# A change to a kernel

A Trainium2 kernel in raw Bass. Each change is traced through the code before it is run; then its result is given, and at the end why.

## The inputs

From the reference program:

~~~python
D_MODEL = 1024
BATCH = 1
SEQ = 256
DEPTH = 1
CONV_DIM = 512
CONV_WIDTH = 3
NSA_HEADS = 8
NSA_KV_GROUPS = 2
NSA_HPG = NSA_HEADS // NSA_KV_GROUPS
NSA_HEAD_DIM = 64
NSA_DIM = NSA_HEADS * NSA_HEAD_DIM
CMP_LEN = 32
CMP_STRIDE = 16
CMP_HIDDEN = 256
SLC_LEN = 64
SLC_TOPN = 8
SLC_FORCE_BONUS = 1e6
WINDOW = 512
NSA_QBLOCK = 64
GDN_HEADS = 4
GDN_HEAD_DIM = 128
GDN_DIM = GDN_HEADS * GDN_HEAD_DIM
GDN_CONV = 4
GDN_CHUNK = 64
N_BRANCH = 3
BRANCH_DIM = 512
IN_SPLITS = (3 * CONV_DIM, NSA_DIM, 6 * NSA_KV_GROUPS * NSA_HEAD_DIM, 3 * NSA_HEADS, 3 * GDN_DIM, GDN_DIM, GDN_HEADS, GDN_HEADS)
D_IN = 3 * CONV_DIM + NSA_DIM + 6 * NSA_KV_GROUPS * NSA_HEAD_DIM + 3 * NSA_HEADS + 4 * GDN_DIM + 2 * GDN_HEADS
MOE_GROUPS = 4
EXPERTS_PER_GROUP = 8
N_EXPERTS = MOE_GROUPS * EXPERTS_PER_GROUP
TOPK_IN_GROUP = 2
EXPERT_FF = 512
MOE_BLOCK = 256
RMS_EPS = 1e-6
NEG_INF = -1e30
DEPTH_2 = 2
CHUNK = 64
Q_BLOCK = 128
N_MIXERS = 2
EPS = 1e-6
MLA_HEADS = 16
MLA_NOPE = 64
def setup_inputs(seed=0):
    out = dict(first_inputs(seed))
    for name, value in second_inputs(seed + 1).items():
        if name != "x":
            out[name + "_2"] = value
    return out
def setup_inputs(seed=0):
    import zlib
    import numpy as np
    out = dict(_drawn_inputs(seed))
    spreads = {}
    factors = {'nsa_qk_gain': 6.034,
     'cmp_pe': 8.0,
     'gdn_out_gain': 4.513,
     'b_gate': 8.0,
     'b_router_group': 5.425,
     'b_router_expert': 4.423,
     'mla_q_norm_2': 8.0,
     'mla_kv_norm_2': 4.15,
     'ssm_conv_b_2': 15.08,
     'ssm_d_2': 10.47,
     'ssm_norm_2': 3.048}
    for name, (base, spread) in spreads.items():
        noise = np.random.default_rng([zlib.crc32(name.encode()), seed]).standard_normal(out[name].shape)
        drawn = base * np.exp(spread * noise) if base else spread * noise
        out[name] = __import__('jax').numpy.asarray(drawn.astype(out[name].dtype))
    for name, factor in factors.items():
        out[name] = (out[name] * factor).astype(out[name].dtype)
    return out
~~~

## The kernel

This version passes the check below. Parts that the changes do not touch are left out, as marked.

~~~python
import math
from contextlib import ExitStack, nullcontext
import concourse.bass as bass
import numpy as np
from concourse import mybir
F32 = mybir.dt.float32
F32R = mybir.dt.float32r
U32 = mybir.dt.uint32
I32 = mybir.dt.int32
ALU = mybir.AluOpType
MUL, ADD, SUB, MIN, MAX, POW = ALU.mult, ALU.add, ALU.subtract, ALU.min, ALU.max, ALU.pow
ACT = mybir.ActivationFunctionType
AX = mybir.AxisListType
P = 128
T = 256
NT = T // P
# ... lines 17 to 20 left out
PARTS, PART = 4, 1024
EPS = 1e-6
BIG = 1e30
class Signal:
    def __init__(self, sem):
        self.sem, self.n, self.now, self.table, self.total = sem, 0, {}, None, 1
    def up(self, *name, by=1):
        self.n += by
        if name:
            self.now[name] = self.n
        return self.sem, by
    def of(self, *name):
        return self.sem, 1 if self.table is None else self.table[name]
    def last(self):
        return self.sem, self.n
    def end(self):
        return self.sem, self.total
# ... lines 38 to 53 left out
    def take(self, p, *use):
        while self.turn % 4 in self.held:
            self.turn += 1
        b = self.turn % 4
        self.turn += 1
        if self.holds[b] is not None and self.table is not None:
            for sem, value in self.emptied[self.holds[b]]:
                p.wait_ge(sem, value)
        self.holds[b], self.place[use] = use, b
        return self.pairs[b]
# ... lines 64 to 69 left out
    def of(self, *use):
        return self.pairs[self.table[use] if self.table else 0]
    def empty(self, signal, *use):
        self.now.setdefault(use, []).append(signal.last())
# ... lines 74 to 110 left out
    def empty(self, signal, u):
        if u >= 0:
            self.now[u] = signal.last()
class Split:
# ... lines 115 to 127 left out
    def end(self, unit):
        return self.first[unit] + self.count[unit]
# ... lines 130 to 143 left out
    def make_lo(self, v, upto):
        while self.lo_n < upto:
            n = self.lo_n
            unit, view, _, last = self.parts[n]
            src = view(self.ring.slot(unit))
            hi, lo = self.buffers(n, src.shape)
            v.wait_ge(self.hi_made.sem, n + 1)
            v.tensor_tensor(lo, src, hi.bitcast(F32), SUB).then_inc(*self.lo_made.up())
            if last:
                self.ring.empty(self.lo_made, unit)
            self.lo_n += 1
    def take(self, p, n):
        unit, view, _, _ = self.parts[n]
        p.wait_ge(self.lo_made.sem, n + 1)
        return self.buffers(n, view(self.ring.slot(unit)).shape)
    def multiplied(self, unit):
        return self.used.sem, self.end(unit)
# ... lines 161 to 175 left out
def finished(e, *stages):
    for st in stages:
        for s in st.signals:
            if s.total:
                e.wait_ge(*s.end())
# ... lines 181 to 188 left out
def rows(w, k0=0, k1=None):
# ... lines 190 to 211 left out
ADA_PAIRS = 6144 // 1024
# ... lines 213 to 219 left out
        self.name, self.n_exp, self.F, self.three, self.cap, self.most_over = name, n_exp, F, three, cap, most_over
# ... lines 221 to 225 left out
        self.moe, self.st, self.banks, self.ring, self.split, self.in_rows = moe, st, banks, ring, split, in_rows
# ... lines 227 to 231 left out
def block(nc, A, out):
# ... lines 233 to 237 left out
    names = ("start", "ada", "mix", "gdn", "nsa", "merge", "proj", "moe1", "moe1_over", "mla", "ffn", "ssm", "ssm_out", "moe2",
             "moe2_over", "last")
    S = {name: Stage(name, semaphore) for name in names}
# ... lines 241 to 248 left out
    banks = Banks([psum[:, n, :] for n in range(4)])
# ... lines 250 to 255 left out
    split = Split(ring, w_hi, w_lo, semaphore, "w")
# ... lines 257 to 271 left out
    gains = sb("gains", [P, 4, 64])
# ... lines 273 to 340 left out
    kv = sb("kv", [P, NT, 768], where=ns)
# ... lines 342 to 346 left out
    nqT = hT[0:64, :, :]
    nkT = sb("nkT", [64, 4, T], where=ns)
    dup = sb("dup", [P, 4, NT, P], where=ns)
    kcT = sb("kcT", [P, 4, T], where=ns)
    fl = sb("fl", [P, 2, 16, 32], where=ns)
    nsa_s2 = sb("nsa_s2", [P, 4, T], where=ns)
    h1, h2 = (nsa_s2[:, n, 0:P] for n in range(2))
    h1T = sb("h1T", [P, 4, 32], where=ns)
# ... lines 355 to 362 left out
    nsa_pT = [dup[:, :, :, :].rearrange("p a t c -> p (a t) c"),
              kcT[:, :, :].rearrange("p a t -> p (a t)").rearrange("p (n c) -> p n c", n=8)]
# ... lines 365 to 442 left out
    mla_mx, mla_den = (gains[:, n, 0:32].rearrange("p (n h) -> p n h", h=4) for n in range(2))
# ... lines 444 to 496 left out
    unit = {}
    def columns_unit(name, w, c0, n, views=None):
        unit[name] = ring.add(lambda e: rows(w[:, c0:c0 + n]), w.shape[0] // P * n)
        if views:
            split.add(unit[name], views)
    def ada_units(layer, n0, n1):
        for c in range(2 * n0, 2 * n1):
            columns_unit(("ada", layer, c), A["ada_w_2"][layer], 512 * c, 512)
    for n, c0 in enumerate((0, 512, 1024)):
        columns_unit(("conv", n), w_in, c0, 512, feature_parts())
    for n, c0 in enumerate((O_GQ, O_GQ + 512, O_GQ + 1024, O_GZ)):
        columns_unit(("gdn", n), w_in, c0, 512, feature_parts())
    def gate_unit(r, half):
        columns_unit(("gate", r, half), w_gate, 1024 * r + 512 * half, 512, row_parts(512))
    def branch_unit(r, half):
        columns_unit(("branch", r, half), w_branch[r], 512 * half, 512, row_parts(512, 4))
    gate_unit(0, 0)
    ada_units(0, 0, 3)
# ... lines 515 to 529 stand in the diff
    branch_unit(1, 0)
    branch_unit(1, 1)
    for half in range(2):
        columns_unit(("out", half), w_out, 512 * half, 512, row_parts(512))
# ... lines 534 to 541 left out
        for k0 in range(0, M.n_k, 4):
# ... lines 543 to 568 left out
    ada_units(1, 0, 1)
# ... lines 570 to 572 left out
    ada_units(1, 1, ADA_PAIRS)
    for half in range(2):
        mla_out_unit(half)
    ff_chunks = [min(512, 2816 - c0) // P for c0 in range(0, 2816, 512)]
# ... lines 577 to 581 left out
    for name, g in (("b", 0), ("c", 0), ("x", 0), ("z", 0), ("x", 1), ("z", 1), ("x", 2), ("z", 2), ("x", 3), ("z", 3)):
        c0 = {"z": 512 * g, "x": 2048 + 512 * g, "b": 4096, "c": 4608}[name]
        columns_unit(("ssm", name, g), ssm_in, c0, 512, row_parts(512) if name == "z" else feature_parts())
# ... lines 585 to 589 left out
    split_ends = (split.end(unit["out", 1]), split.end(unit["ssm_out", 3]), len(split.parts))
# ... lines 591 to 599 left out
    def norm_act(a, st, xn, ss):
        a.activation(xn[:, 0, :], x[:, 0, :], ACT.Square, scale=1.0 / 32, accum_out=ss[:, 0:1]).then_inc(*st.act.up("mean"))
    def norm_rows_act(a, st, xn, ss, by_rows=False):
        a.wait_ge(*st.pool.of("rstd"))
        a.activation(*norm_rows(xn, 1, by_rows), ACT.Copy, scale=ss[:, 1:2]).then_inc(*st.act.up("xn"))
# ... lines 605 to 615 left out
    def rsqrt_pool(g, st, dst, scale, *name):
        settle(g, g.tensor_scalar(dst, dst, scale, EPS, MUL, ADD), st.pool)
        r, n = dst.shape[0], dst.shape[-1]
        g.tensor_tensor(dst, dst, exponent[0:r, 0, 0:n] if len(dst.shape) == 2 else exponent[0:r, :, 0:n], POW).then_inc(*st.pool.up(*name))
    def norm_dve(v, st, xn, ss, gain, shift, h, by_rows=False, beside=None):
# ... lines 621 to 624 left out
        for k4 in (0, 4):
            v.wait_ge(*st.pe.of("hT", k4))
            ps = banks.of(st.name, "hT", k4)
            for k in range(2):
                src = ps[:, k * T:(k + 1) * T]
                if shift is None:
                    ins = v.tensor_scalar(hT[:, k4 + k, :], src, gain(k4 + k), None, MUL)
                else:
                    ins = v.tensor_scalar(hT[:, k4 + k, :], src, gain(k4 + k), shift(k4 + k), MUL, ADD)
# ... lines 634 to 650 left out
    def norm_turned_act(a, st, h, gain, shift):
        for k4 in (0, 4):
            a.wait_ge(*st.pe.of("hT", k4))
            ps = banks.of(st.name, "hT", k4)
            for k in (2, 3):
                a.activation(hT[:, k4 + k, :], ps[:, k * T:(k + 1) * T], ACT.Identity if shift else ACT.Copy, scale=gain(k4 + k),
# ... lines 657 to 663 left out
        ps = banks.take(p, "unit", u)
# ... lines 665 to 672 left out
    def by_token_pe(p, u, h, outs, first=0, kt=KD, more=None, k_first=0, ready=None):
        k0 = first
        for n in range(split.first[u], split.end(u)):
# ... lines 676 to 691 left out
    def by_halves_pe(p, u, h, outs, done, first, kt, k_first=0):
        parts = [split.take(p, n) for n in range(split.first[u], split.end(u))]
# ... lines 694 to 703 left out
    def transposes(p, ps, jobs):
        for n, src in enumerate(jobs):
            r, c = src.shape[0], src.shape[1]
            ins = p.transpose(ps[0:c, n * P:n * P + r], src, ident[0:r, 0:r])
        return ins
# ... lines 709 to 749 left out
    def start_sync(s):
# ... lines 751 to 765 left out
        load(gains[:, :, :].rearrange("p a b -> p (a b)"),
# ... lines 767 to 782 left out
    def start_pe(p):
        st = S["start"]
        p.wait_ge(*consts.of("ident"))
        p.wait_ge(*staged_loaded.end())
        ps = banks.take(p, "start", "cols")
# ... lines 788 to 790 left out
    def start_dve(v):
        st = S["start"]
        v.wait_ge(*staged_loaded.end())
        v.wait_ge(*consts.of("ident"))
        v.wait_ge(*st.pe.of("cols"))
        ps = banks.of("start", "cols")
# ... lines 797 to 801 left out
        st = S["mix"]
# ... lines 803 to 808 left out
    def mix_act(a):
        st = S["mix"]
        cap = split_ends[0]
        a.wait_ge(*staged_loaded.end())
# ... lines 813 to 847 left out
    def mix_dve(v):
        st = S["mix"]
        d = st.dve
        cap = split_ends[0]
# ... lines 852 to 856 left out
        for n in range(3):
            split.make_lo(v, split.end(unit["conv", n]) + PARTS)
# ... lines 859 to 861 left out
        ps = banks.of("unit", u).rearrange("p (f t) -> p f t", f=4)
# ... lines 863 to 867 left out
        for n in range(3):
            split.make_lo(v, min(split.end(unit["gdn", n]) + PARTS, cap))
# ... lines 870 to 876 left out
        split.make_lo(v, min(split.end(unit["gdn", 3]) + PARTS, cap))
    def ada_pe(p, layer, n):
        st = S["ada"]
        p.wait_ge(*S["start"].act.of("cond"))
        ps = banks.take(p, "ada", layer, n)
        pair = [unit["ada", layer, 2 * n + half] for half in range(2)]
        w = [ring.slot(u).rearrange("p (k n) -> p k n", k=KD) for u in pair]
        for u in pair:
            p.wait_ge(*ring.loaded(u))
        for k in range(KD):
            for quarter in range(4):
                c0 = 256 * (quarter % 2)
                ins = p.matmul(ps[32 * quarter:32 * quarter + 32, 0:256], cond[:, k:k + 1].to_broadcast([P, 32]),
                               w[quarter // 2][:, k, c0:c0 + 256], start=k == 0, stop=k == KD - 1)
        ins.then_inc(*st.pe.up("ada", layer, n))
        for u in pair:
            ring.empty(st.pe, u)
    def ada_act(a, layer, n):
        st = S["ada"]
        a.wait_ge(*st.pe.of("ada", layer, n))
        if n:
            a.wait_ge(*st.pe.of("ada_turned", layer, n - 1))
        a.copy(ada_row[:, 0:256], banks.of("ada", layer, n)[:, 0:256]).then_inc(*st.act.up("ada", layer, n))
        banks.empty(st.act, "ada", layer, n)
    def ada_turn_pe(p, layer, n):
        st = S["ada"]
        p.wait_ge(*st.act.of("ada", layer, n))
        ps = banks.take(p, "ada_turned", layer, n)
        for f in range(2):
            ins = product(p, ps[:, 4 * f:4 * f + 4], [(ada_row[:, f * P:(f + 1) * P], ident[:, 0:P:32])])
        ins.then_inc(*st.pe.up("ada_turned", layer, n))
    def ada_turn_dve(v, layer, n):
        st = S["ada"]
        v.wait_ge(*st.pe.of("ada_turned", layer, n))
        c0 = 48 * layer + 8 * n
        v.tensor_copy(mod_all[:, c0:c0 + 8].rearrange("p (g f) -> p f g", f=2),
                      banks.of("ada_turned", layer, n)[:, 0:8].rearrange("p (f g) -> p f g", f=2)).then_inc(*st.dve.up())
        banks.empty(st.dve, "ada_turned", layer, n)
# ... lines 915 to 918 left out
    def merge_step_pe(p, r, step):
        half, n, u, part = merge_part(r, step)
        if n == 0 or n == 4:
            if n == 0:
                sums_let_go(r, half)
            banks.take(p, "unit", u)
            banks.hold("unit", u)
        ps = banks.held_by("unit", u)
        hi, lo = split.take(p, part)
        h, k0, kt = (h_mix, 2 * n, KD) if n < 4 else (ys_, 2 * n - 8, 4)
        if n == 4:
            p.wait_ge(*branch_made(r))
        for t in range(NT):
            o = ps[:, t * 512:(t + 1) * 512]
            for k in range(2):
                ins = split_product(p, o, tiles(h, k0 + k, slice(t * P, (t + 1) * P)), (hi[:, k, :], lo[:, k, :]),
                                    k0 + k == 0, k0 + k == kt - 1 and n > 3)
            if n == 3:
                row = 2 * r + half
                ins = p.matmul(o, ident[0:6, row:row + 1].to_broadcast([6, P]), rows512[:, :], start=False, stop=True)
        ins.then_inc(*split.used.up())
        if r != 1 and n == 5:
            banks.let_go("unit", unit["gate", r, half])
        if r == 1 and step in (7, 4):
            banks.let_go("unit", unit["gate", 1, 0 if step == 7 else 1])
# ... lines 944 to 947 left out
    def branch_made(r):
        if r == 1:
            return S["nsa"].dve.of("ys")
        return S["mix"].dve.of("ys") if r == 0 else S["merge"].dve.of("ys", r)
    def merge_step_act(a, r, step):
        half, n, u, part = merge_part(r, step)
        if n == 4 and r != 1:
            gate_act(a, r, half)
        split.make_hi(a, min(part + PARTS, split_ends[0]))
    def gate_act(a, r, half):
        st = S["merge"]
# ... lines 959 to 964 left out
        a.activation(sg[:, :, :], halves_of(banks.of("unit", u)), ACT.Sigmoid).then_inc(*st.act.up("sg", r, half))
        banks.empty(st.act, "unit", u)
    def merge_step_dve(v, r, step):
        half, n, u, part = merge_part(r, step)
        if n == 0 and half and r != 1:
            merge_dve(v, r, half - 1)
        split.make_lo(v, min(part + PARTS, split_ends[0]))
    def merge_dve(v, r, half):
        st = S["merge"]
# ... lines 974 to 996 left out
    def merge_beside_pe(p, n):
        for r, step in beside_steps(n):
            merge_step_pe(p, r, step)
    def merge_beside_act(a, n):
        for r, step in beside_steps(n):
            if (r, step) == (1, 6):
                gate_act(a, 1, 0)
            merge_step_act(a, r, step)
        if n == 13:
            gate_act(a, 1, 1)
    def merge_beside_dve(v, n):
        for r, step in beside_steps(n):
            if (r, step) == (1, 0):
                merge_dve(v, 2, 1)
            merge_step_dve(v, r, step)
# ... lines 1012 to 1016 left out
        st = S["mix"]
# ... lines 1018 to 1037 left out
    def gdn_pe(p):
        st = S["gdn"]
        e = st.pe
        finished(p, S["mix"])
        p.wait_ge(*small.end())
        ps = banks.take(p, "thin")
# ... lines 1044 to 1046 left out
        ada_pe(p, 0, 0)
# ... lines 1048 to 1054 left out
        ada_turn_pe(p, 0, 0)
        ada_pe(p, 0, 1)
        p.wait_ge(*st.dve.of("g"))
        ps = banks.take(p, "sums")
        product(p, ps[:, 0:8], [(upper[:, :], g8)])
        product(p, ps[:, 8:16], [(ones[:, :], g8)]).then_inc(*e.up("sums"))
        ps = banks.take(p, "rows")
# ... lines 1062 to 1064 left out
        ada_turn_pe(p, 0, 1)
        p.wait_ge(*st.dve.of("qk"))
        ps = banks.take(p, "kk")
# ... lines 1068 to 1070 left out
        ps = banks.take(p, "kq")
# ... lines 1072 to 1074 left out
        ada_pe(p, 0, 2)
        p.wait_ge(*st.dve.of("L"))
        ps = banks.take(p, "LT")
        transposes(p, ps, [L[:, n, :] for n in range(8)]).then_inc(*e.up("LT"))
        ps = banks.take(p, "k")
        transposes(p, ps, [kT(n % 4, n // 4) for n in range(8)]).then_inc(*e.up("k"))
        ps = banks.take(p, "v")
        transposes(p, ps, [qkvT[:, 8 + n % 4, (n // 4) * P:(n // 4 + 1) * P] for n in range(8)]).then_inc(*e.up("v"))
        p.wait_ge(*st.dve.of("XT", 0))
        ps = banks.take(p, "X")
        transposes(p, ps, [XT[:, n, :] for n in range(8)]).then_inc(*e.up("X"))
        for lv in range(1, 7):
# ... lines 1087 to 1095 left out
            merge_step_pe(p, 0, 2 * lv - 2)
# ... lines 1097 to 1105 left out
            merge_step_pe(p, 0, 2 * lv - 1)
            if lv == 1:
                ada_turn_pe(p, 0, 2)
        p.wait_ge(*st.dve.of("XT", 6))
        ps = banks.take(p, "U")
# ... lines 1111 to 1113 left out
        ps = banks.take(p, "WT")
# ... lines 1115 to 1118 left out
        ps = banks.take(p, "ST")
# ... lines 1120 to 1123 left out
        ps = banks.take(p, "WS")
# ... lines 1125 to 1128 left out
        ins.then_inc(*e.up("WS"))
        p.wait_ge(*st.dve.of("U"))
        ps = banks.take(p, "AU")
# ... lines 1132 to 1137 stand in the diff
    def gdn_act(a):
        st = S["gdn"]
        e = st.act
        finished(a, S["mix"])
        a.wait_ge(*small.end())
# ... lines 1143 to 1146 left out
        ada_act(a, 0, 0)
        a.activation(beta[:, :, :], thin[:, :, 24:28], ACT.Sigmoid).then_inc(*e.up("beta"))
        a.activation(gates[:, :, :], thin[:, :, 0:24], ACT.Sigmoid).then_inc(*e.up("gates"))
# ... lines 1150 to 1156 left out
        for half in range(2):
            a.wait_ge(*e.of("ln", half))
            a.activation(rs[:, 4 * half:4 * half + 4, :], rs[:, 4 * half:4 * half + 4, :], ACT.Exp, scale=-0.5).then_inc(*e.up("rs", half))
        ada_act(a, 0, 1)
# ... lines 1161 to 1166 left out
        ada_act(a, 0, 2)
# ... lines 1168 to 1173 left out
        for lv in range(1, 7):
# ... lines 1175 to 1177 left out
            merge_step_act(a, 0, 2 * lv - 2)
            merge_step_act(a, 0, 2 * lv - 1)
# ... lines 1180 to 1182 left out
        a.wait_ge(*st.pe.of("WT"))
        a.copy(LT[:, 0:4, :], banks.of("WT")[:, 0:512].rearrange("p (n c) -> p n c", n=4)).then_inc(*e.up("WT"))
        banks.empty(e, "WT")
# ... lines 1186 to 1191 stand in the diff
        v.wait_ge(*st.act.of("ea"))
        for t in range(NT):
            settle(v, v.tensor_tensor(g_[:, t, :], thin[:, t, 28:32], gdn_ab[:, 4:8], ADD), d)
# ... lines 1195 to 1201 left out
        ada_turn_dve(v, 0, 0)
# ... lines 1203 to 1211 left out
        ada_turn_dve(v, 0, 1)
# ... lines 1213 to 1225 left out
        ps = eight(banks.of("k"))
# ... lines 1227 to 1235 left out
        for lv in range(1, 7):
# ... lines 1237 to 1239 left out
            if lv > 1:
                gdn_newton(v, lv - 1)
                if lv == 2:
                    ada_turn_dve(v, 0, 2)
            merge_step_dve(v, 0, 2 * lv - 2)
            merge_step_dve(v, 0, 2 * lv - 1)
# ... lines 1246 to 1267 left out
        st = S["gdn"]
# ... lines 1269 to 1275 left out
    def attention_pe(p, st, s, pT, jobs, beside=None):
# ... lines 1277 to 1306 left out
    def attention_act(a, st, s, pT, mx, den, scale, jobs, beside=None):
        for n in range(len(jobs) + AHEAD):
            if n < len(jobs):
# ... lines 1310 to 1312 left out
                for j in range(4):
                    a.activation(sv[:, j, :], sv[:, j, :], ACT.Exp, bias=mx[:, n, j:j + 1], scale=scale,
# ... lines 1315 to 1328 left out
    def attention_dve(v, st, s, mx, den, scale, jobs, score, finish, beside=None):
        for n in range(len(jobs) + AHEAD + 1):
            if n < len(jobs):
# ... lines 1332 to 1341 left out
                v.tensor_scalar(mx[:, n, :], mx[:, n, :], -scale, None, MUL).then_inc(*st.dve.up("max", n))
# ... lines 1343 to 1349 left out
    class Job:
        def __init__(self, nk, queries, keys, values, **more):
            self.nk, self.queries, self.keys, self.values = nk, queries, keys, values
            self.parts = [(k0, min(P, nk - k0)) for k0 in range(0, nk, P)]
            self.br, self.t, self.h0 = more["br"], more["t"], more["h0"]
            self.ready = more.get("ready")
    nsa_units = ((q, 0, 512), (kv, 0, 512), (kv, 512, 256))
    def nsa_job(br, t, h0):
        b = br - 1
        if br == 0:
            return Job(15, lambda j: nqT[:, h0 + j, t * P:(t + 1) * P],
                       lambda j: kcT2[:, 15 * ((h0 + j) // 4):15 * ((h0 + j) // 4) + 15],
                       lambda j, c: vc[:, (h0 + j) // 4, :], br=br, t=t, h0=h0)
        return Job((t + 1) * P, lambda j: nqT[:, h0 + j, t * P:(t + 1) * P], lambda j: nkT[:, 2 * b + (h0 + j) // 4, :],
                   lambda j, c: kv[:, c, 384 + 256 * b + 64 * ((h0 + j) // 4):384 + 256 * b + 64 * ((h0 + j) // 4) + 64],
                   br=br, t=t, h0=h0)
    nsa_jobs = [nsa_job(br, t, h0) for br in range(3) for t in range(NT) for h0 in (0, 4)]
    def nsa_pool(g):
# ... lines 1368 to 1380 left out
        st = S["nsa"]
        for k0, n in ((0, 8), (8, 2), (10, 2)):
# ... lines 1383 to 1386 left out
    def nsa_pe(p):
        st = S["nsa"]
        e = st.pe
        for n, (_, _, w) in enumerate(nsa_units):
# ... lines 1391 to 1411 stand in the diff
        ps = banks.take(p, "cmp")
        for u in pair:
            p.wait_ge(*ring.loaded(u))
        for k in range(16):
            for quarter in range(4):
                j, c0 = quarter // 2, P * (quarter % 2)
                ins = p.matmul(ps[32 * quarter:32 * quarter + 32, 0:P], fl[:, j, k, :], w[j][:, k, c0:c0 + P], start=k == 0, stop=k == 15)
# ... lines 1419 to 1430 stand in the diff
        product(p, ps[0:64, 512:542], [(cmp_w2[:, 1, c, :], h1T[:, 2 + c, 0:30]) for c in range(2)]).then_inc(*e.up("kc"))
        merge_step_pe(p, 2, 2)
        p.wait_ge(*st.dve.of("kc"))
        ps = banks.take(p, "kcT2")
        p.transpose(ps[0:64, 0:30], kc[:, 0, :], ident[0:30, 0:30])
# ... lines 1436 to 1443 stand in the diff
    def nsa_act(a):
        st = S["nsa"]
        e = st.act
        cap = split_ends[0]
        finished(a, S["gdn"])
        branch_hi_act(a, 2)
        for n, (dst, c0, w) in enumerate(nsa_units):
            u = unit["nsa", n]
            split.make_hi(a, min(split.end(u) + PARTS, cap))
# ... lines 1453 to 1460 stand in the diff
            banks.empty(e, "nqT", h0)
# ... lines 1462 to 1479 stand in the diff
        settle(a, a.copy(kc[:, 0, :], banks.of("kc")[0:30, 0:64]), e)
        banks.empty(e, "kc")
        a.activation(kc[:, 1, :], kc[:, 0, :], ACT.Square, accum_out=rc[:, :]).then_inc(*e.up("rc"))
        merge_step_act(a, 2, 2)
        a.wait_ge(*st.pe.of("kcT2"))
        ps = banks.of("kcT2")
        a.copy(kcT2[:, :], ps[0:64, 0:30]).then_inc(*e.up())
        a.copy(vc[:, 0, :], ps[0:15, 128:192]).then_inc(*e.up())
# ... lines 1488 to 1498 stand in the diff
        w = nsq[:, :, 0:64 * n]
        settle(v, v.tensor_tensor(w, heads, heads, MUL), d)
# ... lines 1501 to 1506 stand in the diff
            settle(v, v.tensor_tensor(vt, vt, rn[:, t, k0:k0 + n].unsqueeze(2).to_broadcast([P, n, 64]), MUL), d)
            if scale != 1.0:
                settle(v, v.tensor_scalar(vt, vt, scale, None, MUL), d)
            settle(v, v.tensor_tensor(vt, vt, gain.unsqueeze(1).to_broadcast([P, n, 64]), MUL), d, "normed")
    def nsa_score(v, job, ps, s):
        for j in range(4):
            v.scalar_tensor_tensor(s[:, j, :], (distc if job.br == 0 else dist)[:, job.t, 0:job.nk], -SLOPES[job.h0 + j],
                                   ps[:, j, :], MUL, ADD).then_inc(*S["nsa"].dve.up())
    def nsa_finish(v, job, ps, den):
        d = S["nsa"].dve
        v.wait_ge(*d.last())
        settle(v, v.reciprocal(wgt[:, :], den), d)
        settle(v, v.tensor_tensor(wgt[:, :], wgt[:, :], gates[:, job.t, 8 * job.br + job.h0:8 * job.br + job.h0 + 4], MUL), d)
        if job.br == 0:
            settle(v, v.tensor_scalar(wgt[:, :], wgt[:, :], seen[:, job.t:job.t + 1], None, MUL), d)
        for j in range(4):
            y = yn[:, job.t, 64 * (job.h0 + j):64 * (job.h0 + j) + 64]
# ... lines 1524 to 1526 left out
                v.scalar_tensor_tensor(y, ps[:, j, :], wgt[:, j:j + 1], y, MUL, ADD).then_inc(*d.up("yn"))
    def nsa_dve(v):
        st = S["nsa"]
# ... lines 1530 to 1546 stand in the diff
            for gr in range(2):
                toks = kcT[:, 2 * j + gr, :].rearrange("p (c s) -> p s c", s=16)
                for odd in range(2):
                    r = slice(64 * odd, 64 * odd + 64)
                    for half in range(2):
# ... lines 1552 to 1563 stand in the diff
        merge_step_dve(v, 2, 2)
        v.wait_ge(*st.pool.of("rc"))
        settle(v, v.tensor_scalar(kc[:, 0, :], kc[:, 0, :], rc[:, :], None, MUL), d)
        v.tensor_tensor(kc[:, 0, :], kc[:, 0, :], gains[0:30, 1, :], MUL).then_inc(*d.up("kc"))
# ... lines 1568 to 1573 stand in the diff
        banks.empty(d, "ynT")
    def merge_pe(p):
        p.wait_ge(*S["nsa"].dve.of("ys"))
        for half in range(2):
            for n in (4, 5):
                merge_step_pe(p, 1, 6 * half + n)
            banks.let_go("unit", unit["branch", 1, half])
    def merge_act(a):
        finished(a, S["nsa"])
        for half in range(2):
            for n in (4, 5):
                merge_step_act(a, 1, 6 * half + n)
    def merge_rest_dve(v):
        for half in range(2):
            for n in (4, 5):
                merge_step_dve(v, 1, 6 * half + n)
# ... lines 1590 to 1607 left out
    def proj_pe(p):
        st = S["proj"]
# ... lines 1610 to 1616 left out
    def proj_act(a):
        st = S["proj"]
# ... lines 1619 to 1621 left out
    def proj_dve(v):
        st = S["proj"]
        turned_dve(v, st, mT, KD)
        for half in range(2):
            u = unit["out", half]
            split.make_lo(v, split_ends[0])
            dst = x[:, :, 512 * half:512 * half + 512]
            v.wait_ge(*split.multiplied(u))
            v.tensor_tensor(dst, dst, halves_of(banks.of("unit", u)), ADD).then_inc(*st.dve.up("x"))
            banks.empty(st.dve, "unit", u)
    def logits_pe(p, st, w):
        ps = banks.take(p, st.name, "logits")
# ... lines 1634 to 1641 left out
    def gates_pool(g, M):
# ... lines 1643 to 1646 left out
        g.iota(M.beyond[:, :, :], pattern=[[P, M.blocks], [1, P]], base=M.cap, channel_multiplier=0,
# ... lines 1648 to 1671 left out
        ps = banks.take(p, st.name, "places")
# ... lines 1673 to 1675 left out
    def places_dve(v, st, M, beside=None):
# ... lines 1677 to 1682 left out
        ps = banks.of(st.name, "places")
        settle(v, v.tensor_scalar(M.over[:, :], ps[0:1, 512:512 + n], float(M.cap), None, ALU.is_gt), d)
        if M.blocks > 1:
            settle(v, v.scalar_tensor_tensor(M.over[:, :], ps[0:1, 512:512 + n], float(M.cap + P), M.over[:, :], ALU.is_gt, ADD), d)
# ... lines 1687 to 1689 left out
    def table_dve(v, st, M, k0=0, k1=None):
# ... lines 1691 to 1719 left out
        M, st = run.moe, run.st
        p.wait_ge(*st.dve.of("sel", i))
        ps = run.banks.take(p, st.name, "xg", i)
# ... lines 1723 to 1726 left out
        M, st = moe2, S["moe2"]
        h, k0 = h_rows[step // 2], 4 * (step % 2)
        p.wait_ge(*st.dve.of("rows"))
        p.wait_ge(*st.dve.of("sel_pair", j))
        ps = banks.take(p, "pair", j, step)
# ... lines 1732 to 1736 left out
        M, st = moe2, S["moe2"]
        k0 = 4 * (step % 2)
# ... lines 1739 to 1746 left out
        M, st = moe2, S["moe2"]
# ... lines 1748 to 1754 left out
        M, st = run.moe, run.st
# ... lines 1756 to 1763 left out
        M, st = run.moe, run.st
        p.wait_ge(*st.dve.of("mid", i, ch))
        ps = run.banks.take(p, st.name, "mid", i, ch)
# ... lines 1767 to 1770 left out
        M, st = run.moe, run.st
        p.wait_ge(*st.dve.of("selg", i))
        ps = run.banks.take(p, st.name, "selgT", i)
# ... lines 1774 to 1777 left out
        M, st = run.moe, run.st
# ... lines 1779 to 1805 left out
        ps = run.banks.take(p, st.name, "down", i)
        for k0 in range(0, M.n_k, 4):
# ... lines 1808 to 1830 left out
    def hi_after(a, run, u):
        if run.three:
            run.split.make_hi(a, min(run.split.end(u) + PARTS, split_ends[2]))
    def lo_after(v, run, u):
        if run.three:
            run.split.make_lo(v, min(run.split.end(u) + PARTS, split_ends[2]))
    def mid_act(a, run, i, ch):
        M, st = run.moe, run.st
        nf = M.chunks[ch] // P
        ps = run.banks.of(st.name, "mid", i, ch)[:, 0:nf * P]
# ... lines 1841 to 1850 left out
        M, st = run.moe, run.st
# ... lines 1852 to 1868 left out
        for k0 in range(0, M.n_k, 4):
# ... lines 1870 to 1874 left out
        M, st = run.moe, run.st
# ... lines 1876 to 1880 left out
        M, st = run.moe, run.st
# ... lines 1882 to 1885 left out
        ps = eight(run.banks.of(st.name, "xg", i))
# ... lines 1887 to 1892 left out
        M, st = run.moe, run.st
# ... lines 1894 to 1902 left out
        M, st = run.moe, run.st
# ... lines 1904 to 1911 left out
        M, st = run.moe, run.st
# ... lines 1913 to 1935 left out
        for k0 in range(0, M.n_k, 4):
# ... lines 1937 to 2013 left out
        M, st = moe1, S["moe1"]
        p.wait_ge(*st.dve.of("xg", i))
        ps = banks.take(p, "moe1", "gu", i)
# ... lines 2017 to 2030 left out
        ps = banks.take(p, "moe1", "mid", i)
# ... lines 2032 to 2034 left out
        ps = banks.take(p, "moe1", "selgT", i)
        transposes(p, ps, [M.selg[:, t, :] for t in range(NT)]).then_inc(*st.pe.up("selgT", i))
        p.wait_ge(*st.act.of("midT", i))
        ps = banks.take(p, "moe1", "down", i)
# ... lines 2039 to 2049 left out
        M, st = moe1, S["moe1"]
# ... lines 2051 to 2070 left out
        M, st = moe1, S["moe1"]
# ... lines 2072 to 2079 left out
        M, st = moe1, S["moe1"]
# ... lines 2081 to 2087 left out
        M, st = moe1, S["moe1"]
# ... lines 2089 to 2095 left out
        M, st = moe1, S["moe1"]
# ... lines 2097 to 2124 left out
    def groups_dve(v):
# ... lines 2126 to 2128 left out
        for i in range(last + 1):
# ... lines 2130 to 2134 left out
            else:
                v.wait_ge(*positions.end())
# ... lines 2137 to 2163 left out
        st = S["moe1"]
# ... lines 2165 to 2169 left out
        st = S["moe1"]
        finished(a, S["proj"])
        norm_act(a, st, xn_ffn, ss_ffn)
        norm_rows_act(a, st, xn_ffn, ss_ffn, by_rows=True)
# ... lines 2174 to 2180 left out
        st = S["moe1"]
# ... lines 2182 to 2228 left out
    def modulation_gains_dve(v, st, layer):
        d = st.dve
        settle(v, v.tensor_tensor(mod[:, :], mod_all[:, 48 * layer:48 * layer + 48], colrange("ada_b_2", 48 * layer, 48 * layer + 48), ADD), d)
        for s_ in range(2):
            g0 = 16 * layer + 8 * s_
            v.scalar_tensor_tensor(fgain[:, s_, :], mod[:, 24 * s_ + 8:24 * s_ + 16], 1.0, colrange("norm_g_2", g0, g0 + 8),
                                   ADD, MUL).then_inc(*d.up("gains"))
# ... lines 2236 to 2249 left out
    def mla_job(g4, t):
        h4, buf = 4 * g4, g4 % 2
# ... lines 2252 to 2264 left out
        st = S["mla"]
# ... lines 2266 to 2283 left out
        attention_pe(p, st, mla_s, mla_pT, mla_jobs, beside=mla_beside_pe)
# ... lines 2285 to 2291 left out
    def uq_pe(p, c):
        st = S["mla"]
# ... lines 2294 to 2296 left out
        for c0, n in uq_cuts:
# ... lines 2298 to 2300 left out
            ins.then_inc(*st.pe.up("uq", c, c0))
        ring.empty(st.pe, u)
    def uq_act(a, c):
        st = S["mla"]
        for c0, n in uq_cuts:
            a.wait_ge(*st.pe.of("uq", c, c0))
            a.copy(mq[:, :, 768 * c + c0:768 * c + c0 + n], halves_of(banks.of("uq", c, c0))[:, :, 0:n]).then_inc(*st.act.up("mq", c))
            banks.empty(st.act, "uq", c, c0)
    def ukv_pe(p, c):
        st = S["mla"]
# ... lines 2311 to 2313 left out
        ps = banks.take(p, "ukv", c)
# ... lines 2315 to 2321 left out
        st = S["mla"]
# ... lines 2323 to 2382 left out
        st = S["mla"]
        h4 = 4 * g4
        p.wait_ge(*st.dve.of("kcat", g4))
        ps = banks.take(p, "mqT", g4)
        transposes(p, ps, [mq[:, t, 96 * (h4 + j):96 * (h4 + j) + 96] for j in range(4) for t in range(NT)]).then_inc(*st.pe.up("mqT", g4))
        ps = banks.take(p, "mkT", g4)
        transposes(p, ps, [kcat[:, g4 % 2, t, j, :] for j in range(4) for t in range(NT)]).then_inc(*st.pe.up("mkT", g4))
    def heads_act(a, g4):
        st = S["mla"]
# ... lines 2392 to 2398 left out
        st = S["mla"]
# ... lines 2400 to 2418 left out
    def mla_act(a):
        st = S["mla"]
        e = st.act
        cap = split_ends[1]
# ... lines 2423 to 2427 left out
        a.wait_ge(*st.dve.of("gains"))
        norm_turned_act(a, st, h_mla, modulated_gain(0), modulated_shift(0))
        for n, (c0, w) in enumerate(((0, 512), (512, 160))):
# ... lines 2431 to 2437 left out
            a.copy(lat[:, :, c0:c0 + w], halves_of(banks.of("unit", u))[:, :, 0:w]).then_inc(*e.up("lat", n))
# ... lines 2439 to 2467 left out
        st = S["mla"]
# ... lines 2469 to 2488 left out
    def mla_dve(v):
        st = S["mla"]
        d = st.dve
        cap = split_ends[1]
# ... lines 2493 to 2528 left out
        st = S["ffn"]
# ... lines 2530 to 2542 left out
    def ffn_act(a):
        st = S["ffn"]
        cap = split_ends[1]
# ... lines 2546 to 2562 left out
    def ffn_dve(v):
        st = S["ffn"]
        d = st.dve
        cap = split_ends[1]
# ... lines 2567 to 2577 left out
            v.tensor_tensor(gated_ff[:, 0:nf * T], sil_ff[:, c % 2, 0:nf * T], banks.of("unit", u)[:, 0:nf * T], MUL).then_inc(*d.up("gated", c))
# ... lines 2579 to 2613 left out
        ps = banks.held_by("unit", u)
# ... lines 2615 to 2627 left out
        st = S["ssm"]
        p.wait_ge(*st.act.of("silu", "x", g))
        ps = banks.take(p, "xs", g)
        transposes(p, ps, [ssm_x(g)[:, f, t * P:(t + 1) * P] for t in range(NT) for f in range(4)]).then_inc(*st.pe.up("xs", g))
    def ssm_pe(p):
        st = S["ssm"]
# ... lines 2634 to 2637 left out
        ps = banks.take(p, "dt")
# ... lines 2639 to 2645 left out
        ps = banks.take(p, "daT")
# ... lines 2647 to 2649 left out
        ps = banks.take(p, "cs")
# ... lines 2651 to 2682 left out
        st = S["ssm"]
# ... lines 2684 to 2692 left out
        st = S["ssm"]
        p.wait_ge(*st.dve.of("gated", g))
        ps = banks.take(p, "z_turned", g)
        transposes(p, ps, [z[:, t, f * P:(f + 1) * P] for f in range(4 * g, 4 * g + 4) for t in range(NT)]).then_inc(*st.pe.up("z_turned", g))
    def decays_pe(p, h):
        ps = banks.take(p, "decay", h)
        product(p, ps[:, 0:T], [(ident[:, h:h + 1].to_broadcast([P, P]), csT[:, :])]).then_inc(*S["ssm"].pe.up("decay", h))
    def ssm_upad_act(a, name, g):
        st = S["ssm"]
# ... lines 2702 to 2710 left out
        st = S["ssm"]
# ... lines 2712 to 2732 left out
    def ssm_silu_act(a, name, g):
        n, c0, dst = conv_of(name, g)
        a.wait_ge(*S["ssm"].dve.of("conv", n))
        for f in range(4):
            a.activation(dst[:, f, :], dst[:, f, :], ACT.Silu, bias=col("ssm_conv_b_2", c0 + f)).then_inc(*S["ssm"].act.up("silu", name, g))
    def xs_act(a, g):
        st = S["ssm"]
# ... lines 2740 to 2745 left out
        st = S["ssm"]
# ... lines 2747 to 2750 left out
    def ssm_act(a):
        st = S["ssm"]
        e = st.act
        cap = split_ends[1]
# ... lines 2755 to 2759 left out
        a.wait_ge(*st.dve.of("gains"))
# ... lines 2761 to 2808 left out
    def decays_act(a, h):
        st = S["ssm"]
# ... lines 2811 to 2816 left out
        ps = banks.of("decay", h)
        a.activation(M[:, 0:T], ps[:, 0:T], ACT.Relu, bias=cs[:, 0, h:h + 1], scale=-1.0).then_inc(*st.act.up())
        settle(a, a.activation(M[:, T:T + P], ps[:, P:T], ACT.Relu, bias=cs[:, 1, h:h + 1], scale=-1.0), st.act)
        banks.empty(st.act, "decay", h)
        a.activation(M[:, :], M[:, :], ACT.Exp, scale=-1.0).then_inc(*st.act.up("decay", h))
    def weigh_dve(v, h):
        st = S["ssm"]
# ... lines 2824 to 2828 left out
        st = S["ssm"]
# ... lines 2830 to 2837 left out
    def ssm_conv_dve(v, name, g, f):
        n, c0, dst = conv_of(name, g)
# ... lines 2840 to 2845 left out
        st = S["ssm"]
# ... lines 2847 to 2853 left out
        st = S["ssm"]
# ... lines 2855 to 2858 left out
        st = S["ssm"]
# ... lines 2860 to 2863 left out
        st = S["ssm"]
# ... lines 2865 to 2868 left out
        st = S["ssm"]
# ... lines 2870 to 2877 left out
        st = S["ssm"]
        v.wait_ge(*st.act.of("zT", g))
        v.tensor_tensor(zT_parts[g][1][:, :, :], zs[:, g % 2, :, :], zT_parts[g][0][:, :, :].bitcast(F32), SUB).then_inc(*st.dve.up("zT", g))
    def ssm_dve(v):
        st = S["ssm"]
        d = st.dve
        cap = split_ends[1]
# ... lines 2885 to 2950 left out
        st = S["ssm_out"]
# ... lines 2952 to 2967 left out
        st = S["ssm_out"]
# ... lines 2969 to 2993 left out
        st = S["moe2"]
# ... lines 2995 to 3002 left out
        st = S["moe2"]
# ... lines 3004 to 3018 left out
        st = S["moe2"]
# ... lines 3020 to 3024 left out
        st = S["moe2"]
# ... lines 3026 to 3034 left out
    def last_dve(v):
        st = S["last"]
# ... lines 3037 to 3041 left out
        v.wait_ge(*final_gain.end())
# ... lines 3043 to 3046 left out
        st = S["last"]
# ... lines 3048 to 3145 left out
~~~

## The check

Each version is built for the chip and then run in the instruction-level simulator with its race detector on. The run must end, and the outputs must be finite and agree with the reference within bounds. A version can fail by a data race, a semaphore race, a deadlock, NaN or inf, wrong values, a read of memory that it has not written, or a refusal by the build. The simulator fills memory that was never written with NaN and refuses most reads of bytes that still belong to an earlier tile.

## Change 1, to the kernel above

~~~diff
--- before.py
+++ after.py
@@ -515,15 +515,17 @@
     branch_unit(0, 0)
     gate_unit(0, 1)
     branch_unit(0, 1)
+    ada_units(0, 3, 4)
     columns_unit(("nsa", 0), w_in, O_Q, 512, row_parts(512))
     columns_unit(("nsa", 1), w_in, O_KV, 512, row_parts(512))
+    ada_units(0, 4, 5)
     columns_unit(("nsa", 2), w_in, O_KV + 512, 256, row_parts(256))
     gate_unit(2, 0)
-    ada_units(0, 3, ADA_PAIRS)
     for j in range(2):
         columns_unit(("cmp", j), A["cmp_w1"][0][j], 0, 256)
     branch_unit(2, 0)
     gate_unit(2, 1)
+    ada_units(0, 5, ADA_PAIRS)
     branch_unit(2, 1)
     gate_unit(1, 0)
     gate_unit(1, 1)
@@ -1132,6 +1134,7 @@
         for n in range(8):
             ins = product(p, ps[:, n * P:(n + 1) * P], [(atT[:, n, :], L[:, n, :])])
         ins.then_inc(*e.up("AU"))
+        ada_pe(p, 0, 3)
         p.wait_ge(*st.dve.of("o"))
         ps = banks.take(p, "oT")
         transposes(p, ps, [X[:, n, :] for n in range(8)]).then_inc(*e.up("oT"))
@@ -1186,6 +1189,7 @@
         a.wait_ge(*st.pe.of("ST"))
         a.copy(Z[:, 0:4, :], banks.of("ST")[:, 0:512].rearrange("p (n c) -> p n c", n=4)).then_inc(*e.up("ST"))
         banks.empty(e, "ST")
+        ada_act(a, 0, 3)
     def gdn_dve(v):
         st = S["gdn"]
         d = st.dve
@@ -1391,21 +1395,14 @@
             u = unit["nsa", n]
             ps = banks.take(p, "unit", u)
             by_token_pe(p, u, h_mix, [[ps[:, t * 512:t * 512 + w] for t in range(NT)]])
-        ada_pe(p, 0, 3)
-        ada_pe(p, 0, 4)
-        ada_turn_pe(p, 0, 3)
-        ada_pe(p, 0, 5)
-        ada_turn_pe(p, 0, 4)
-        p.wait_ge(*st.dve.of("normed"))
-        for h0 in (0, 4):
-            ps = banks.take(p, "nqT", h0)
-            transposes(p, ps, [q[:, t, 64 * h:64 * h + 64] for h in range(h0, h0 + 4) for t in range(NT)]).then_inc(*e.up("nqT", h0))
-        ps = banks.take(p, "nkT")
-        transposes(p, ps, [kv[:, t, 256 + 256 * b + 64 * gr:256 + 256 * b + 64 * gr + 64]
-                           for b in range(2) for gr in range(2) for t in range(NT)]).then_inc(*e.up("nkT"))
+            if n == 0:
+                ada_turn_pe(p, 0, 3)
+                ada_pe(p, 0, 4)
         p.wait_ge(*st.dve.of("dup"))
         ps = banks.take(p, "kcT")
         transposes(p, ps, [dup[:, jg, t, :] for jg in range(4) for t in range(NT)]).then_inc(*e.up("kcT"))
+        ada_turn_pe(p, 0, 4)
+        merge_step_pe(p, 2, 0)
         p.wait_ge(*st.dve.of("fl"))
         pair = [unit["cmp", j] for j in range(2)]
         w = [ring.slot(u).rearrange("p (k n) -> p k n", k=16) for u in pair]
@@ -1419,12 +1416,17 @@
         ins.then_inc(*e.up("cmp"))
         for u in pair:
             ring.empty(e, u)
-        ada_turn_pe(p, 0, 5)
-        merge_step_pe(p, 2, 0)
+        merge_step_pe(p, 2, 1)
         p.wait_ge(*st.dve.of("h1"))
         ps = banks.take(p, "h1T")
         transposes(p, ps, [h1]).then_inc(*e.up("h1T"))
-        merge_step_pe(p, 2, 1)
+        p.wait_ge(*st.dve.of("normed"))
+        for h0 in (0, 4):
+            ps = banks.take(p, "nqT", h0)
+            transposes(p, ps, [q[:, t, 64 * h:64 * h + 64] for h in range(h0, h0 + 4) for t in range(NT)]).then_inc(*e.up("nqT", h0))
+        ps = banks.take(p, "nkT")
+        transposes(p, ps, [kv[:, t, 256 + 256 * b + 64 * gr:256 + 256 * b + 64 * gr + 64]
+                           for b in range(2) for gr in range(2) for t in range(NT)]).then_inc(*e.up("nkT"))
         p.wait_ge(*st.act.of("h1T"))
         ps = banks.take(p, "kc")
         product(p, ps[0:30, 0:64], [(h1T[:, c, 0:30], cmp_w2[:, 0, c, :]) for c in range(2)])
@@ -1436,8 +1438,10 @@
         p.transpose(ps[0:15, 128:192], vcT[:, 0:15], ident[0:64, 0:64])
         p.transpose(ps[0:15, 256:320], vcT[:, 15:30], ident[0:64, 0:64]).then_inc(*e.up("kcT2"))
         merge_step_pe(p, 2, 3)
+        ada_pe(p, 0, 5)
         p.wait_ge(*st.act.of("vc"))
         attention_pe(p, st, nsa_s, nsa_pT, nsa_jobs, beside=merge_beside_pe)
+        ada_turn_pe(p, 0, 5)
         p.wait_ge(*st.dve.of("yn"))
         ps = banks.take(p, "ynT")
         transposes(p, ps, [yn[:, t, f * P:(f + 1) * P] for f in range(4) for t in range(NT)]).then_inc(*e.up("ynT"))
@@ -1453,8 +1457,20 @@
             a.wait_ge(*split.multiplied(u))
             a.copy(dst[:, :, c0:c0 + w], halves_of(banks.of("unit", u))[:, :, 0:w]).then_inc(*e.up("proj", n))
             banks.empty(e, "unit", u)
-        for n in range(3, ADA_PAIRS):
-            ada_act(a, 0, n)
+            if n == 0:
+                ada_act(a, 0, 4)
+        a.wait_ge(*st.pe.of("kcT"))
+        a.copy(kcT[:, :, :].rearrange("p h t -> p (h t)"), banks.of("kcT")).then_inc(*e.up("kcT"))
+        banks.empty(e, "kcT")
+        merge_step_act(a, 2, 0)
+        a.wait_ge(*st.pe.of("cmp"))
+        a.copy(h1, banks.of("cmp")[:, 0:P]).then_inc(*e.up("h1"))
+        banks.empty(e, "cmp")
+        a.wait_ge(*st.dve.of("h2"))
+        a.activation(h2, h2, ACT.Sigmoid, scale=2.0 * math.sqrt(2.0 / math.pi)).then_inc(*e.up("h2"))
+        a.wait_ge(*st.pe.of("h1T"))
+        a.copy(h1T[:, :, :].rearrange("p n c -> p (n c)"), banks.of("h1T")[:, 0:P]).then_inc(*e.up("h1T"))
+        banks.empty(e, "h1T")
         for h0 in (0, 4):
             a.wait_ge(*st.pe.of("nqT", h0))
             a.copy(nqT[:, h0:h0 + 4, :].rearrange("p h t -> p (h t)"), banks.of("nqT", h0)[0:64, :]).then_inc(*e.up())
@@ -1462,18 +1478,6 @@
         a.wait_ge(*st.pe.of("nkT"))
         a.copy(nkT[:, :, :].rearrange("p h t -> p (h t)"), banks.of("nkT")[0:64, :]).then_inc(*e.up())
         banks.empty(e, "nkT")
-        a.wait_ge(*st.pe.of("kcT"))
-        a.copy(kcT[:, :, :].rearrange("p h t -> p (h t)"), banks.of("kcT")).then_inc(*e.up("kcT"))
-        banks.empty(e, "kcT")
-        a.wait_ge(*st.pe.of("cmp"))
-        a.copy(h1, banks.of("cmp")[:, 0:P]).then_inc(*e.up("h1"))
-        banks.empty(e, "cmp")
-        merge_step_act(a, 2, 0)
-        a.wait_ge(*st.dve.of("h2"))
-        a.activation(h2, h2, ACT.Sigmoid, scale=2.0 * math.sqrt(2.0 / math.pi)).then_inc(*e.up("h2"))
-        a.wait_ge(*st.pe.of("h1T"))
-        a.copy(h1T[:, :, :].rearrange("p n c -> p (n c)"), banks.of("h1T")[:, 0:P]).then_inc(*e.up("h1T"))
-        banks.empty(e, "h1T")
         merge_step_act(a, 2, 1)
         a.wait_ge(*st.pe.of("kc"))
         a.copy(vcT[:, :], banks.of("kc")[0:64, 512:542]).then_inc(*e.up())
@@ -1488,11 +1492,12 @@
         a.copy(vc[:, 1, :], ps[0:15, 256:320]).then_inc(*e.up("vc"))
         banks.empty(e, "kcT2")
         merge_step_act(a, 2, 3)
+        ada_act(a, 0, 5)
         attention_act(a, st, nsa_s, nsa_pT, nsa_mx, nsa_den, 1.0, nsa_jobs, beside=merge_beside_act)
         a.wait_ge(*st.pe.of("ynT"))
         a.wait_ge(*split.multiplied(unit["branch", 2, 1]))
         a.copy(ys_[0][:, :, :].rearrange("p f t -> p (f t)"), banks.of("ynT")).then_inc(*e.up("ynT"))
-    def nsa_norm_dve(v, buf, c0, n, gain, scale, k0):
+    def nsa_squares_dve(v, buf, c0, n, k0):
         st = S["nsa"]
         d = st.dve
         heads = buf[:, :, c0:c0 + 64 * n]
@@ -1501,6 +1506,10 @@
         for t in range(NT):
             settle(v, v.tensor_reduce(rn[:, t, k0:k0 + n], w[:, t, :].rearrange("p (n d) -> p n d", d=64), AX.X, ADD),
                    d, "squares", k0)
+    def nsa_norm_dve(v, buf, c0, n, gain, scale, k0):
+        st = S["nsa"]
+        d = st.dve
+        heads = buf[:, :, c0:c0 + 64 * n]
         v.wait_ge(*st.pool.of("rn", k0))
         for t in range(NT):
             vt = heads[:, t, :].rearrange("p (n d) -> p n d", d=64)
@@ -1530,17 +1539,18 @@
         d = st.dve
         cap = split_ends[0]
         branch_lo_dve(v, 2)
-        for n in range(3):
-            split.make_lo(v, min(split.end(unit["nsa", n]) + PARTS, cap))
-        v.wait_ge(*st.act.of("proj", 2))
-        nsa_norm_dve(v, q, 0, 8, gains[:, 0, :], 64.0 ** -0.5, 0)
-        nsa_norm_dve(v, kv, 256, 2, gains[:, 2, :], 1.0, 8)
-        nsa_norm_dve(v, kv, 512, 2, gains[:, 3, :], 1.0, 10)
+        split.make_lo(v, min(split.end(unit["nsa", 1]) + 1, cap))
+        v.wait_ge(*st.act.of("proj", 0))
+        nsa_squares_dve(v, q, 0, 8, 0)
+        split.make_lo(v, min(split.end(unit["nsa", 1]) + PARTS, cap))
+        v.wait_ge(*st.act.of("proj", 1))
         for jg in range(4):
             for c in range(2):
                 v.tensor_copy(dup[:, jg, :, 64 * c:64 * c + 64], kv[:, :, 64 * jg:64 * jg + 64]).then_inc(*d.up("dup"))
+        nsa_squares_dve(v, kv, 256, 2, 8)
+        split.make_lo(v, min(split.end(unit["nsa", 2]) + PARTS, cap))
         ada_turn_dve(v, 0, 3)
-        ada_turn_dve(v, 0, 4)
+        nsa_norm_dve(v, q, 0, 8, gains[:, 0, :], 64.0 ** -0.5, 0)
         v.memset(fl[:, :, :, 30:32], 0.0).then_inc(*d.up("fl"))
         v.wait_ge(*st.act.of("kcT"))
         for j in range(2):
@@ -1552,12 +1562,16 @@
                         pe_cols = colrange("cmp_pe", 16 * j + 8 * half, 16 * j + 8 * half + 8)[r, :]
                         v.tensor_tensor(fl[r, j, 8 * half:8 * half + 8, 15 * gr:15 * gr + 15], toks[r, odd:16:2, half:half + 15],
                                         pe_cols.unsqueeze(2).to_broadcast([64, 8, 15]), ADD).then_inc(*d.up("fl"))
-        ada_turn_dve(v, 0, 5)
+        v.wait_ge(*st.act.of("proj", 2))
+        nsa_squares_dve(v, kv, 512, 2, 10)
+        merge_step_dve(v, 2, 0)
+        ada_turn_dve(v, 0, 4)
+        nsa_norm_dve(v, kv, 256, 2, gains[:, 2, :], 1.0, 8)
+        nsa_norm_dve(v, kv, 512, 2, gains[:, 3, :], 1.0, 10)
         v.wait_ge(*st.act.of("h1"))
         settle(v, v.tensor_tensor(h2, h1, h1, MUL), d)
         settle(v, v.tensor_scalar(h2, h2, 0.044715, 1.0, MUL, ADD), d)
         v.tensor_tensor(h2, h2, h1, MUL).then_inc(*d.up("h2"))
-        merge_step_dve(v, 2, 0)
         v.wait_ge(*st.act.of("h2"))
         v.tensor_tensor(h1, h1, h2, MUL).then_inc(*d.up("h1"))
         merge_step_dve(v, 2, 1)
@@ -1568,6 +1582,7 @@
         merge_step_dve(v, 2, 3)
         v.wait_ge(*consts.of("dist"))
         attention_dve(v, st, nsa_s, nsa_mx, nsa_den, 1.0, nsa_jobs, nsa_score, nsa_finish, beside=merge_beside_dve)
+        ada_turn_dve(v, 0, 5)
         v.wait_ge(*st.act.of("ynT"))
         v.tensor_tensor(ys_[1][:, :, :].rearrange("p f t -> p (f t)"), banks.of("ynT"),
                         ys_[0][:, :, :].rearrange("p f t -> p (f t)").bitcast(F32), SUB).then_inc(*d.up("ys"))
~~~

### Trace

**Step 1. Hunks in order.**
- Units: ada columns 3, 4 and 5 move. The ring order becomes branch(0,1), ada3 pair, nsa0, nsa1, ada4 pair, nsa2, gate(2,0), cmp pair, branch(2,0), gate(2,1), ada5 pair, branch(2,1).
- gdn_pe: `ada_pe(p, 0, 3)` between AU and oT (one PSUM bank, two ring slots).
- gdn_act: `ada_act(a, 0, 3)` at its end (`ada_row`).
- nsa_pe: ada turn 3 and ada 4 go after unit nsa0; the nqT/nkT transposes go after h1T; turn 4 and merge (2,0) go before cmp.
- nsa_pe: ada 5 before attention, its turn after it.
- nsa_act: ada 4 inside the unit loop; kcT, h1, h2 and h1T come before nqT and nkT; ada 5 before attention.
- nsa_dve: squares split from norm; `make_lo` cut into three calls; ada turns 3, 4 and 5 moved.

**Step 2. ada_row and the ada chain.** `ada_act` for n waits `st.pe.of("ada_turned", layer, n - 1)`. For n=3, turn 2 was issued in gdn at lv 1. For n=4, turn 3 stands just before ada_pe 4 on PE. For n=5, turn 4 stands after kcT. Each overwrite of `ada_row` therefore follows its last reader through a semaphore. mod_all columns 8n..8n+7 stay disjoint.

**Step 3. Split norms.** `rn` columns 0-7, 8-9 and 10-11 are written under "squares" 0, 8 and 10 in that order, the order of the Pool loop `((0, 8), (8, 2), (10, 2))`. DVE reads q after "proj" 0. It reads kv columns 0-383 after "proj" 1, which covers 0-511, and kv 512-639 after "proj" 2. The norm waits `st.pool.of("rn", k0)`. `nsq` reuse is settled on both operations. Nothing is read before its writer, and "normed" ends on the last k0=10 norm, ahead of PE's nqT.

**Step 4. Split parts.** A 512-wide nsa or gate unit has 8*512 = 4096 columns, 4 parts of PART=1024; nsa2 has 2048, 2 parts. Name nsa1's parts a0..a3, nsa2's b0, b1 and gate(2,0)'s c0..c3. The bodies of `buffers` and `make_hi` are left out; `PARTS, PART = 4, 1024` and limits such as `part + PARTS` fit four reused buffers, released by `split.used`. On that reading b0 follows a0, c0 follows a2, c2 follows b0, and c3 follows b1.

DVE calls:
- `split.end(unit["nsa", 1]) + 1` ends at b0, so it needs a0 multiplied.
- `+ PARTS` ends at c1, so it needs a3 multiplied.
- `split.end(unit["nsa", 2]) + PARTS` ends at c3, so it needs b0 and b1 multiplied, because `v.wait_ge(self.hi_made.sem, n + 1)` waits for ACT's hi of c3, and that hi must wait for b1 to leave its buffer.

The third call stands directly before `ada_turn_dve(v, 0, 3)`. So DVE reaches turn 3 only after PE has multiplied nsa2.

**Step 5. Can PE reach nsa2 before turn 3 is emptied?** There are four banks: `Banks([psum[:, n, :] for n in range(4)])`. `take` skips banks in `held` and otherwise waits for the previous holder's `emptied` list.

In gdn the merge steps (0, 0..11) run. For half 1, n=4 takes and holds branch(0,1). At n=5 the only printed release is `banks.let_go("unit", unit["gate", r, half])`, the gate's. The branch sum's release is `sums_let_go(r, half)`, called at n=0 of the next half, which for branch(0,1) is merge (2,0). Its body is left out; its name and place give that role, and neither the printed end of gdn_pe nor nsa_pe releases the bank. That leaves three banks A, B and C until merge (2,0).

PE takes in nsa, three banks cycling:
- nsa0 takes A.
- ada turn 3 takes B.
- ada 4 takes C.
- nsa1 takes A, waiting for nsa0's ACT copy "proj" 0. That copy comes before `ada_act(a, 0, 4)`, so it arrives.
- nsa2 takes B, waiting for ("ada_turned", 0, 3) to be emptied.

The only emptying of that use is `banks.empty(st.dve, "ada_turned", layer, n)` in `ada_turn_dve`, that is, DVE's turn 3.

**Step 6. Closing the cycle.**
- PE at `ps = banks.take(p, "unit", u)` for nsa2 waits for DVE's turn 3.
- DVE stands in `make_lo` at c2, waiting for ACT's hi of c2.
- ACT stands in n=2, `make_hi(... split.end(u) + PARTS ...)`, waiting for b0 to be multiplied.
- b0 is multiplied by PE in nsa2, behind the bank wait.

No timing breaks this: each queue issues in order and each wait's producer lies behind another member's wait. Before the change nsa0, nsa1 and nsa2 took A, B and C consecutively, and turn 3 came later, so no such edge existed.

With no bank held, the rotation would be nsa0 A, turn 3 B, ada 4 C, nsa1 D, nsa2 A. nsa2 would then wait only for "proj" 0, and kcT would inherit turn 3. The finding thus rests on the hold reaching past gdn, and on the four buffers of step 4.

**Step 7. Ring at ada 4.** ada4's loads follow nsa1's. nsa1's hi is made by ACT at n=0 (`split.end(u) + PARTS`), and its lo by DVE's first call in index order before b0, so its slot is released without help from ada 4. No hang there.

**Step 8. Ring at ada 5.** PE reaches ada_pe 5 after merge (2,3), when splits have reached c3+4 exclusive: branch(2,0)'s two parts and one part of gate(2,1). gate(2,1)'s slot is still occupied, so three slots must coexist, the ada pair's two included. The ring's depth is left out; this stays open and is not counted.

**Step 9. Reordered ACT and PE tail.** ACT's h2 wait precedes nqT. DVE makes h2 from "h1" after its last norm, and PE's cmp waits for `fl`, not for that norm. PE's h1T waits DVE h1, which follows ACT's sigmoid; PE's nqT comes after h1T, the same order as ACT's copies. The kc product waits `st.act.of("h1T")`, issued before ACT's nqT copies. DVE's merge (2,0) adds no part beyond c3. These orders agree across the three engines.

**Step 10. Weighing.** The operands are the old ones in new places, and no unordered access was found. The one fault is the PE, DVE and ACT cycle of step 6, met at unit nsa2 on every schedule if branch(0,1)'s bank is still held. The forecast is a deadlock, with doubt left by the unprinted `sums_let_go` and `make_hi`.

Verdict before the run: it deadlocks (chance of passing: 30 in 100).

### Result

The version deadlocked.

~~~text
DeadlockException: Deadlock detected!
simulate(): machine quiescent with 31 timeline(s) still parked — deadlock:
  core 0 I-12332: parked on SemWait { wait: SyncWait { sync_type: semaphore, id: 106, ant_name: Some("ada_dve_done"), wait_mode: sem_ge_imm, wait_value: Some(4), wait_reg: None }, receive_overhead_ns: 12 }
  core 0 I-124: parked on SemWait { wait: SyncWait { sync_type: semaphore, id: 175, ant_name: Some("w_lo_made"), wait_mode: sem_ge_imm, wait_value: Some(54), wait_reg: None }, receive_overhead_ns: 0 }
  core 0 I-1683: parked on SemWait { wait: SyncWait { sync_type: semaphore, id: 118, ant_name: Some("nsa_dve_done"), wait_mode: sem_ge_imm, wait_value: Some(40), wait_reg: None }, receive_overhead_ns: 35 }
  core 0 I-2032: parked on SemWait { wait: SyncWait { sync_type: semaphore, id: 176, ant_name: Some("w_multiplied"), wait_mode: sem_ge_imm, wait_value: Some(49), wait_reg: None }, receive_overhead_ns: 8 }
[cut]
~~~

## Trying a fix

Steps 5 and 6 found this cycle. `ada_dve_done` at 4 is turn 3, the release nsa2's bank needs; `w_multiplied` at 49 is b0, part index 48; `w_lo_made` at 54 follows c3. DVE must therefore empty turn 3 before its third `make_lo`.

~~~diff
--- before.py
+++ after.py
@@ -1549,6 +1549,6 @@
                 v.tensor_copy(dup[:, jg, :, 64 * c:64 * c + 64], kv[:, :, 64 * jg:64 * jg + 64]).then_inc(*d.up("dup"))
         nsa_squares_dve(v, kv, 256, 2, 8)
+        ada_turn_dve(v, 0, 3)
         split.make_lo(v, min(split.end(unit["nsa", 2]) + PARTS, cap))
-        ada_turn_dve(v, 0, 3)
         nsa_norm_dve(v, q, 0, 8, gains[:, 0, :], 64.0 ** -0.5, 0)
         v.memset(fl[:, :, :, 30:32], 0.0).then_inc(*d.up("fl"))
~~~

PE issues turn 3 before nsa1, and DVE reaches it after "proj" 1, with b0 and b1 already made. The bank then empties, nsa2 multiplies b0 and b1, and ACT and DVE can finish c3. The later printed waits trace through without a cycle. Risks are the unprinted ring depth at ada 5, where gate(2,1) and the pair need three slots, and an unprinted alias of `nsq`, now written after `dup`. Passing is somewhat more likely than not. Chance of passing: 64 in 100.

The patched version passed the check.

The pass confirms that emptying turn 3 ahead of the third `make_lo` opens the cycle, and neither named risk, the ring at ada 5 or an alias of `nsq`, made the simulator fail it; the patched version was not run on a chip. It cures the fault: PE issues turn 3 before nsa1, so after "proj" 1 the moved line adds no wait on later PE work. All other placements of the change stay. By the printed waits the line could also stand right after the "proj" 0 wait.

## Why change 1 failed

The deciding rule comes from the code: an in-order queue must not wait on something behind its own wait, and `take` makes each bank's next user wait for its last holder's emptying. Before the change the three nsa units took their banks in a row, with no ada turn between them. The unmet semaphore waits would hang a chip too (not run); the Trainium skill's page "Debugging Trainium Hangs" names unsatisfiable waits as a cause.

The trace in hindsight. Steps 4 to 6 decided it, and they hold. The cycle has three waits, and the printed message shows two: `ada_dve_done` at 4, which is PE's, and `w_multiplied` at 49, which fits ACT's. DVE's wait on `hi_made` is not among the printed lines, which are cut.

The three `make_lo` calls recount to ends 49, 52 and 54, if every feature unit has four parts. Step 3's order also fits the `nsa_dve_done` wait for 40, likely Pool's for squares 10: 3, 8, 3, 6, 1, 16 and 3 increments, if each `settle` adds one.

Steps 4 and 5 rested on the left-out `buffers`, `make_hi` and `sums_let_go`; the printed wait values support four buffers and the branch(0,1) bank held past gdn.

Step 8's open ring doubt over ada 5 is not a deadlock in the simulator: the patched version keeps that placement and passes.

To carry over. When a PSUM-using step is slipped between units that rotate through a few banks, find which later take inherits its bank, and check that the engine emptying it does not first wait on work behind that take, including split parts made ahead into reused buffers.
